# A change to a kernel

A Trainium2 kernel in raw Bass. Each change is traced through the code before it is run; then its result is given, and at the end why.

## The inputs

From the reference program:

~~~python
D_MODEL = 1024
BATCH = 1
SEQ = 256
DEPTH = 2
HEAD_DIM = 64
HGRN_WIDTH = D_MODEL // 4
HGRN_HEADS = HGRN_WIDTH // HEAD_DIM
HGRN_KEY_DIM = HEAD_DIM
HGRN_VAL_DIM = HEAD_DIM
HGRN_KEY_WIDTH = HGRN_HEADS * HGRN_KEY_DIM
HGRN_CHUNK = 64
ATTN_WIDTH = 3 * D_MODEL // 8
ATTN_HEADS = ATTN_WIDTH // HEAD_DIM
DILATED_PAIRS = ((128, 1), (512, 4), (2048, 16))
ATTN_BLOCK = 128
NUM_BUCKETS = 32
MAX_DISTANCE = 2048
SSM_WIDTH = D_MODEL - HGRN_WIDTH - ATTN_WIDTH
SSM_HEADS = SSM_WIDTH // HEAD_DIM
SSM_GROUPS = 2
SSM_STATE = 128
SSM_CONV = 4
SSM_CHUNK = 64
SSM_CONV_CH = SSM_WIDTH + 2 * SSM_GROUPS * SSM_STATE
MIX_WIDTH = HGRN_WIDTH + ATTN_WIDTH + SSM_WIDTH
IN_SIZES = (HGRN_KEY_WIDTH, HGRN_KEY_WIDTH, HGRN_WIDTH, HGRN_WIDTH, ATTN_WIDTH, ATTN_WIDTH, ATTN_WIDTH, SSM_WIDTH, SSM_CONV_CH, SSM_HEADS)
IN_COLS = 2 * HGRN_KEY_WIDTH + 2 * HGRN_WIDTH + 3 * ATTN_WIDTH + SSM_WIDTH + SSM_CONV_CH + SSM_HEADS
PEER_HEADS = 8
PEER_NKEYS = 128
PEER_DKEY = 128
def setup_inputs(seed=0):
    out = dict(first_inputs(seed))
    for name, value in second_inputs(seed + 1).items():
        if name != "x":
            out[name + "_2"] = value
    return out
def setup_inputs(seed=0):
    import zlib
    import numpy as np
    out = dict(_drawn_inputs(seed))
    spreads = {}
    factors = {'hgrn_norm_w': 6.446,
     'q_norm_w': 8.0,
     'k_norm_w': 8.0,
     'rel_bias': 3.554,
     'ssm_d': 5.503,
     'ssm_norm_w': 3.073,
     'ffn_norm_w': 8.0,
     'peer_w_query': 2.682,
     'peer_sub_keys': 2.692,
     'peer_down': 2.978,
     'peer_up': 2.681,
     'norm_mix_2': 4.598,
     'norm_ffn_2': 2.954,
     'norm_final_2': 8.21,
     'rg_conv_b_2': 3.059,
     'rg_b_a_2': 29.031,
     'rg_b_x_2': 22.028,
     'nsa_b_gate_2': 64.0,
     'nsa_pe_k_2': 64.0,
     'nsa_pe_v_2': 64.0}
    for name, (base, spread) in spreads.items():
        noise = np.random.default_rng([zlib.crc32(name.encode()), seed]).standard_normal(out[name].shape)
        drawn = base * np.exp(spread * noise) if base else spread * noise
        out[name] = jnp.asarray(drawn.astype(out[name].dtype))
    for name, factor in factors.items():
        out[name] = (out[name] * factor).astype(out[name].dtype)
    return out
~~~

## The kernel

This version passes the check below. Parts that the changes do not touch are left out, as marked.

~~~python
from contextlib import ExitStack
import numpy as np
import concourse.bass as bass
from concourse import mybir
F32 = mybir.dt.float32
U32 = mybir.dt.uint32
U8 = mybir.dt.uint8
ALU = mybir.AluOpType
ACT = mybir.ActivationFunctionType
AX = mybir.AxisListType
P = 128
T = 256
TT = T // P
D = 1024
KD = D // P
DEPTH = 2
# ... lines 17 to 27 left out
NKEYS = 128
HYBRID_BLOCKS = 11
NSA_BLOCKS = 9
RG_BLOCKS_N = 7
# ... lines 32 to 37 stand in the diff
MAX_DISTANCE = 2048
NH = 16
NG = 4
# ... lines 41 to 63 left out
CHOICE_AT = 57
KEY_BANKS = ((2, 3), (6, 7), (4, 5), (6, 7))
LATE_ROWS_AT = 48
# ... lines 67 to 73 stand in the diff
    s = slot_of(section, b)
    earlier = sum(slot_of(n, i) == s for n in range(section) for i in range(SECTION_BLOCKS[n]))
# ... lines 76 to 98 left out
class Chain:
    def __init__(self, eng, sem):
        self.eng, self.sem, self.n = eng, sem, 0
    def begin(self, sem):
        self.sem, self.n = sem, 0
    def add(self, ins):
        self.n += 1
        ins.then_inc(self.sem, 1)
    def sync(self):
        self.eng.wait_ge(self.sem, self.n)
# ... lines 109 to 111 left out
def program(nc, I, out):
    ctx = ExitStack()
    with ctx:
        def sb(n, s, d=F32):
            return ctx.enter_context(nc.sbuf_tensor(n, s, d))
        ring = sb("weight_ring", [P, SLOTS * SLOT])
        X = sb("residual", [P, TT, D])
        HT = sb("hidden_T", [P, KD, T])
# ... lines 120 to 139 left out
        bank = [ctx.enter_context(nc.psum_tensor(f"bank{i}", [P, 512], F32)) for i in range(8)]
# ... lines 141 to 194 left out
        XN = at4(TT, D)
# ... lines 196 to 239 left out
        ncol = at6(16)
# ... lines 241 to 247 left out
        mlp_more = at7(MLP_RING - 4, 2048)
        WSUM = at7(2, 4, 512)
        ASUM = at7(2, 4, P)
        act_c = at7(4, T)
# ... lines 252 to 260 stand in the diff
        YST = stat[:, 184:196]
        front_names = (
            "norm_squares norm_mean norm_root norm_scaled norm_turned norm_hidden "
            "proj_done proj_out_act proj_out_dve out_added "
# ... lines 265 to 274 left out
        section_names = "hidden_ready stream_added dve_chain".split()
# ... lines 276 to 286 left out
        S = {n: ctx.enter_context(nc.semaphore(n)) for n in front_names + "nsa_copied nsa_gates nsa_loaded nsa_query nsa_aside nsa_part_added final_out".split()}
        section_own = [{} for _ in range(DEPTH + 2)]
        for early in range(DEPTH):
            for n, first in enumerate(section_names + step_names + peer_names):
                later = (section_names + mlp_names + late_names[early].split())[n:n + 1]
                sem = ctx.enter_context(nc.semaphore("_or_".join([f"{first}_in_{early}"] + [f"{name}_in_{DEPTH + early}" for name in later])))
                section_own[early][first] = sem
                for name in later:
                    section_own[DEPTH + early][name] = sem
# ... lines 296 to 312 left out
        block = ctx.enter_context(nc.Block())
        def enter(section):
            S.update(section_own[section])
        @block.sync
        def _(sp):
            def block(n, b, load):
                s = slot_of(n, b)
                sp.dma_start(ring[:, s * SLOT:(s + 1) * SLOT], load(b)).then_inc(block_loaded[s], 16)
            def dense(n, load, loaded=SLOTS):
                for b in range(loaded, SECTION_BLOCKS[n]):
                    if b >= SLOTS:
                        sp.wait_ge(S["proj_done"], 2 * (b - SLOTS + 1) + 2 * (b == HYBRID_BLOCKS - 1))
                    block(n, b, load)
            def clear(group):
                for name in group:
                    sp.sem_clear(S[name])
            def clear_section(section):
                for sem in section_own[section].values():
                    sp.sem_clear(sem)
            def mixer_loads():
                sp.dma_start(TOEP, bass.AP(tensor=toep_dram.tensor, offset=0, ap=[[1, P], [384, AH], [1, T]])).then_inc(
# ... lines 334 to 355 stand in the diff
                    r, earlier = buffer_of(l, i), earlier_in_buffer(l, i)
                    if not earlier:
                        sp.wait_ge(S["proj_done"], 2 * last_in_slot[r // 2] + 2)
                    elif earlier[-1] < PAIRS // 2:
                        sp.wait_ge(S["hidden_ready"], 2 * (earlier[-1] + 1))
                    else:
                        sp.wait_ge(S["step_used"], earlier[-1] + 1 - PAIRS // 2)
                    sp.dma_start(ring[:, r * 2048:(r + 1) * 2048], load(i)).then_inc(S[f"step_loaded{r}"], 16)
                    if i == PAIRS // 2 + 16:
                        sp.wait_ge(S["hidden_kept"], kept(NKEYS - 1))
                        sp.wait_ge(S["gated"], GROUPS)
# ... lines 367 to 371 left out
                sp.wait_ge(S["late_gated"], NKEYS - 1 - CUT[0])
                sp.wait_ge(S["pair_added"], TILES - GBUF)
                for b in range(SLOTS):
                    if b:
                        sp.wait_ge(S["step_used"], PAIRS // 2 - 4 + 2 * b)
# ... lines 377 to 380 left out
            sp.dma_start(X[:, 0, :], x[:, 0, :]).then_inc(rows_loaded[0], 16)
            sp.dma_start(X[:, 1, :], x[:, 1, :]).then_inc(rows_loaded[1], 16)
            sp.dma_start(ident[:], I["c_ident"]).then_inc(first_loaded, 16)
            block(0, 0, hybrid_block[0])
            for dst, name in ((lball, "lower_bounds_in"), (arena[:, 30300:31324].rearrange("p (l t) -> p l t", t=P), "c_masks"),
                              (causal, "c_causal"), (anti, "c_anti"), (iota, "c_iota")):
                sp.dma_start(dst[:], I[name]).then_inc(const_loaded, 16)
            sp.dma_start(arena[0:NUM_BUCKETS + 1, 31600:31600 + AH], I["rel_bias_aug"]).then_inc(const_loaded, 16)
            sp.dma_start(arena[0:NUM_BUCKETS + 1, 31700:31700 + 384], I["c_bucket"]).then_inc(const_loaded, 16)
            sp.wait_ge(block_loaded[0], 16)
            block(0, 1, hybrid_block[0])
            block(0, 2, hybrid_block[0])
            sp.wait_ge(bias_ready, 1)
            sp.dma_start(toep_dram, arena[0:AH, 32200:32200 + 384]).then_inc(bias_stored, 16)
            sp.wait_ge(bias_stored, 16)
# ... lines 396 to 400 left out
            sp.wait_ge(S["back_turned"], TT)
# ... lines 402 to 405 left out
            sp.wait_ge(S["back_turned"], TT)
            enter(2)
            for dst, name in ((ncol, "cols_nsa"), (nrow, "rows_nsa"), (ZC[:, :, 2, 0:32], "pe_nsa"), (W2, "w2_nsa"), (dcon, "c_distance"),
                              (valid, "c_valid")):
                src = I[name].partition_broadcast(P) if name == "rows_nsa" else I[name]
                sp.dma_start(dst, src).then_inc(S["nsa_loaded"], 16)
# ... lines 412 to 417 left out
            for tt in range(TT):
                sp.wait_ge(S["final_out"], tt + 1)
                sp.dma_start(y[:, tt, :], XN[:, tt, :]).then_inc(out_stored, 16)
            sp.wait_ge(out_stored, 16 * TT)
        @block.tensor
        def _(pe):
            mm = nc.tensor.matmul
# ... lines 425 to 440 stand in the diff
            def turn_rows(src, turned):
                for tt in range(TT):
                    for kq in range(2):
                        for k in range(4):
                            last = turn(bank[tt * 2 + kq][:, k * P:(k + 1) * P],
                                        src[:, tt, (kq * 4 + k) * P:(kq * 4 + k + 1) * P])
                        last.then_inc(turned, 1)
            def blk(b):
                s = slot_of(section[0], b)
                pe.wait_ge(block_loaded[s], 16 * loads_until(section[0], b))
                if b >= 2:
                    pe.wait_ge(S["proj_out_act"], b - 1)
                    pe.wait_ge(S["proj_out_dve"], b - 1)
                return ring[:, s * SLOT:(s + 1) * SLOT].rearrange("p (k n) -> p k n", k=KD)
            def rows(b, src, n=512, between={}):
                w = blk(b)
                for tt in range(TT):
                    for k in range(KD):
                        last = mm(bank[4 + 2 * (b % 2) + tt][:, 0:n], src[:, k, tt * P:(tt + 1) * P], w[:, k, 0:n],
# ... lines 460 to 462 left out
                    last.then_inc(S["proj_done"], 1)
            def out_rows(first):
                w = [blk(first), blk(first + 1)]
                for tt in range(TT):
                    for c in range(2):
# ... lines 468 to 470 left out
                        last.then_inc(S["proj_done"], 1)
            def out_halves(first, src, ready):
                w = [blk(first), blk(first + 1)]
                for k0 in (0, KD // 2):
                    pe.wait_ge(ready, k0 + KD // 2)
                    for tt in range(TT):
                        for c in range(2):
                            for k in range(k0, k0 + KD // 2):
                                last = mm(bank[4 + 2 * ((first + c) % 2) + tt][:], src[:, k, tt * P:(tt + 1) * P], w[c][:, k, :],
                                          start=k == 0, stop=k == KD - 1)
                            if k0:
                                last.then_inc(S["proj_done"], 1)
            def columns(b, tiles=4, small=0, between={}):
                w = blk(b)
                for j in range(tiles + bool(small)):
                    m = P if j < tiles else small
                    for k in range(KD):
                        last = mm(bank[4 + 2 * (b % 2) + j // 2][0:m, (j % 2) * T:(j % 2 + 1) * T],
                                  w[:, k, j * P:j * P + m], HT[:, k, :], start=k == 0, stop=k == KD - 1)
                        if k < KD - 1 and (j, k) in between:
# ... lines 491 to 531 stand in the diff
            for _ in range(16):
                mm(bank[5][:, 0:P], pick8[:], pick8[:], start=True, stop=True)
            pe.wait_ge(first_loaded, 16)
            def hybrid(l):
                subk = subks[:, l, :]
                norm(0, 5 if l else None)
                def level(lv):
                    pe.wait_ge(S["level_qk"], lv + 1)
                    if lv == 0:
                        pe.wait_ge(S["proj_out_act"], 1)
# ... lines 542 to 555 left out
                def hgrn_product():
                    pe.wait_ge(S["level_kept"], 9)
                    pe.wait_ge(S["proj_out_act"], 4)
# ... lines 559 to 698 left out
                w_out = [blk(7), blk(8)]
# ... lines 700 to 708 left out
                out_part(1, 0, early)
                pe.wait_ge(S["mix_T"], 5)
# ... lines 711 to 717 stand in the diff
                    if m == 0:
                        pe.wait_ge(params_loaded, 80)
# ... lines 720 to 722 left out
                    for h in range(4):
                        for c in range(2):
                            last = mm(bank[KEY_BANKS[m][c]][:, h * P:(h + 1) * P],
                                      QT[64 * c:64 * c + 64, h0 + h, tt * P:(tt + 1) * P], subk[64 * c:64 * c + 64, :],
# ... lines 727 to 733 stand in the diff
                def token_rows():
                    pe.wait_ge(S["scores_copied"], 8)
                    pe.wait_ge(S["rows_repeated"], 2)
                    for n in range(2):
                        for k in range(KD):
                            last = turn(bank[4 + 2 * n + k // 4][:, (k % 4) * P:(k % 4 + 1) * P], REPEATED[:, n, k, :])
                    last.then_inc(S["pair_rows"], 1)
                def hidden(s):
# ... lines 742 to 748 left out
                    for k in range(KD):
                        last = mm(bank[s % 3][:, 0:DT_TOK], w[:, k * P:(k + 1) * P], HT[:, k, 0:DT_TOK],
                                  start=k == 0, stop=k == KD - 1)
                    last.then_inc(S["hidden_ready"], 1)
# ... lines 753 to 816 left out
                pe.sem_inc(S["down_done"], 1)
# ... lines 818 to 830 left out
            norm(0, 5)
            columns(0, between=hidden_last(0))
            for b in (1, 2):
                columns(b)
            w = blk(3)
# ... lines 836 to 846 left out
                    last.then_inc(S["rg_gates"], 1)
            pe.wait_ge(S["rg_gates"], KD)
# ... lines 849 to 860 stand in the diff
                    for k in range(KD):
                        mm(bank[b - 1][:, tt * 256:(tt + 1) * 256], HT[:, k, tt * P:(tt + 1) * P], w[:, k, 256:512],
                           start=k == 0, stop=k == KD - 1)
                for n in range(2):
                    for k in range(KD):
                        last = mm(bank[4 + 2 * (b % 2) + n][:, 0:T], w[:, k, n * P:(n + 1) * P], HT[:, k, :],
                                  start=k == 0, stop=k == KD - 1)
                    last.then_inc(S["proj_done"], 1)
            rows(3, HT, 48)
            w1 = blk(4).rearrange("p k n -> p (k n)").rearrange("p (w r n) -> p w r n", w=2, r=32)
            pe.wait_ge(S["nsa_loaded"], 16 * 6)
# ... lines 872 to 879 left out
            def cmp_taken():
                pe.wait_ge(S["cmp_hidden"], 4)
                pe.sem_inc(S["proj_done"], 2)
# ... lines 883 to 890 left out
            def nsa_scores(n, br):
                if n or br:
                    pe.wait_ge(S["nsa_biased"], 4 * n + 2 * br)
                if br == 0:
                    if n < 2:
                        pe.wait_ge(S["proj_out_act"], 6)
# ... lines 897 to 934 left out
                    pe.sem_inc(S["proj_done"], 2)
# ... lines 936 to 996 left out
            for c in range(2):
                out_part(0, c, (KD - 1,), out_bank(0, c), False, True).then_inc(S["proj_done"], 1)
# ... lines 999 to 1005 stand in the diff
            for l in range(DEPTH):
                enter(l)
                pool.wait_ge(S["norm_hidden"], 8)
                for n, (t0, t1) in enumerate(((GT0, T), (GT1, GT0))):
                    tokens, times = t1 - t0, P // (t1 - t0)
                    nc.gpsimd.tensor_copy(REPEATED[:, n].rearrange("p k (r t) -> p k r t", t=tokens),
                                          HT[:, :, t0:t1].unsqueeze(2).broadcast_to([P, KD, times, tokens])).then_inc(
# ... lines 1013 to 1055 left out
                    gather(j)
            for section in range(DEPTH, DEPTH + 2):
                enter(section)
# ... lines 1059 to 1069 stand in the diff
            def norm(count, added=None):
                for tt in range(TT):
                    for c in range(2):
                        if added is None:
                            act.wait_ge(rows_loaded[tt], 16)
                        else:
                            act.wait_ge(added, 2 * tt + c + 1)
                        A(JUNK[:, tt, c * 512:(c + 1) * 512], X[:, tt, c * 512:(c + 1) * 512], ACT.Square,
                          accum_out=SST[:, 16 + 2 * tt + c:17 + 2 * tt + c]).then_inc(S["norm_squares"], 1)
                    act.wait_ge(S["norm_mean"], count * TT + tt + 1)
                    A(SST[:, 4 + tt:5 + tt], SST[:, 2 + tt:3 + tt], ACT.Sqrt).then_inc(S["norm_root"], 1)
# ... lines 1081 to 1088 stand in the diff
            act.dma_start(pcols[:], I["cols_h"].rearrange("l p c -> p l c")).then_inc(cols_loaded, 16)
            for l in range(DEPTH):
                act.dma_start(prows[:, l, :], I["rows_h"][l].partition_broadcast(P)).then_inc(params_loaded, 16)
# ... lines 1092 to 1096 left out
            def hybrid(l):
                pdt = pdts[:, l, :]
                norm(0, section_own[l - 1]["stream_added"] if l else None)
# ... lines 1100 to 1103 left out
                act.wait_ge(S["proj_done"], 2)
# ... lines 1105 to 1119 left out
                act.wait_ge(S["proj_out_act"], 4)
# ... lines 1121 to 1132 left out
                act.wait_ge(S["proj_out_act"], 7)
# ... lines 1134 to 1191 left out
                def pair(j):
# ... lines 1193 to 1196 left out
                    A(cpair[:, u:u + 1], cpair[:, u:u + 1], ACT.Copy, scale=picked[:, 1, j:j + 1]).then_inc(S["pair_weight"], 1)
                j = 0
                for s in range(HALF):
# ... lines 1200 to 1207 left out
                    if s == CHOICE_AT:
                        for w in range(3):
                            act.wait_ge(S["choice_turned"], w + 1)
                            A(IT[:, w, :], bank[3 + w][:, 0:DT_TOK], ACT.Copy).then_inc(S["choice_T"], 1)
# ... lines 1212 to 1230 left out
                while j < TILES:
                    if j == LATE_ROWS_PAIR:
                        act.wait_ge(S["pair_rows"], 6)
                        for q in range(2):
                            A(GX[0:TILES2, 0, q * 512:(q + 1) * 512], bank[2 + q][0:TILES2, :], ACT.Copy).then_inc(S["pair_rows"], 1)
                    if j == LATE_ROWS_PAIR + 14:
                        act.wait_ge(S["pair_rows"], 9)
                        for q in range(2):
                            A(GX[:, 0, q * 512:(q + 1) * 512], bank[2 + q][:], ACT.Copy).then_inc(S["pair_rows"], 1)
# ... lines 1240 to 1243 left out
                for q in range(2):
                    A(OT[:, 2 * q:2 * q + 2, :].rearrange("p a b -> p (a b)"), bank[4 + q][:, 0:2 * DT_TOK], ACT.Copy).then_inc(
                        S["down_copied"], 1)
            def stream_act():
                for i in range(STEPS_MLP):
                    act.wait_ge(S["hidden_ready"], i + 1)
                    if i >= 2:
# ... lines 1251 to 1257 stand in the diff
            enter(DEPTH)
            norm(0, section_own[DEPTH - 1]["stream_added"])
            act.wait_ge(S["dt_bent"], 1)
            A(rt[:, 1, :], rt[:, 0, :], ACT.Exp).then_inc(S["dt_exp"], 1)
            act.sem_inc(S["proj_out_act"], 2)
            def gelu_half(b, tiles):
                for half in range(2):
                    act.wait_ge(S["proj_done"], 2 * b + 1 + half)
                    last = A(YG[:, tiles + 2 * half:tiles + 2 * half + 2, :].rearrange("p a b -> p (a b)"),
                             bank[4 + 2 * (b % 2) + half][:], ACT.Gelu_apprx_tanh)
                last.then_inc(S["proj_out_act"], 1)
            gelu_half(2, 0)
            act.wait_ge(S["rg_half"], 1)
            for c in range(KD):
                act.wait_ge(S["rg_gates"], c + 1)
                for g, dst in enumerate((RG_R, RG_I)):
                    A(dst[:, c, :], bank[c % 4][:, g * T:(g + 1) * T], ACT.Sigmoid,
# ... lines 1275 to 1277 left out
            act.sem_inc(S["proj_out_act"], 1)
# ... lines 1279 to 1288 left out
            for b in (1, 2):
                act.wait_ge(S["proj_done"], 2 * b + 1)
                A(VS[:, b - 1, :, :, 0:HD].rearrange("p t g d -> p (t g) d"), bank[b - 1][:].rearrange("p (n d) -> p n d", d=HD), ACT.Copy)
                A((KS[:, 0, :] if b == 1 else KW[:, 0, NC:NC + T]), bank[4 + 2 * (b % 2)][:, 0:T], ACT.Copy).then_inc(
# ... lines 1293 to 1296 left out
            act.sem_inc(S["proj_out_act"], 1)
# ... lines 1298 to 1304 left out
            act.sem_inc(S["proj_out_act"], 1)
# ... lines 1306 to 1320 left out
            def heads_T(k):
                act.wait_ge(S["mix_turned"], k + 1)
                A(OAT[:, k, :], bank[3][:, 0:T], ACT.Copy).then_inc(S["mix_T"], 1)
            nsa_probs(0)
            nsa_probs(1)
            for p in range(NH // 2):
# ... lines 1327 to 1333 left out
                if p < 4:
                    act.wait_ge(S["nsa_aside"], p + 1)
                    A(Q8[:, 4 + p, :], bank[2][:, 0:T], ACT.Copy, scale=HD ** -0.5).then_inc(S["nsa_query"], 1)
                if p == 3:
                    act.wait_ge(S["nsa_query"], 4)
                    act.sem_inc(S["proj_out_act"], 1)
# ... lines 1340 to 1345 left out
        def _(dve):
            V = nc.vector
            chain = Chain(dve, section_own[0]["dve_chain"])
            link, add, sync = chain.link, chain.add, chain.sync
            def bc(ap, shape):
                return ap.broadcast_to(shape)
            def norm_rows(count, tt, weights=None):
                half = SST[:, 16 + 2 * tt:18 + 2 * tt]
                dve.wait_ge(S["norm_squares"], 4 * count + 2 * tt + 1)
                link(V.tensor_scalar(SST[:, tt:tt + 1], half[:, 0:1], 1.0 / D, EPS, ALU.mult, ALU.add))
                dve.wait_ge(S["norm_squares"], 4 * count + 2 * tt + 2)
                V.scalar_tensor_tensor(SST[:, 2 + tt:3 + tt], half[:, 1:2], 1.0 / D, SST[:, tt:tt + 1], ALU.mult, ALU.add).then_inc(
                    S["norm_mean"], 1)
                dve.wait_ge(S["norm_root"], TT * count + tt + 1)
                link(V.reciprocal(SST[:, 6 + tt:7 + tt], SST[:, 4 + tt:5 + tt]))
                if weights is not None:
                    V.scalar_tensor_tensor(XN[:, tt, :], X[:, tt, :], SST[:, 6 + tt:7 + tt], weights, ALU.mult, ALU.mult).then_inc(
                        S["final_out"], 1)
                    return
                for kq in range(2):
                    V.tensor_scalar(XN[:, tt, kq * 512:(kq + 1) * 512], X[:, tt, kq * 512:(kq + 1) * 512], SST[:, 6 + tt:7 + tt], None,
                                    ALU.mult).then_inc(S["norm_scaled"], 1)
# ... lines 1368 to 1395 stand in the diff
            def log1p_exp(x, e, r, z, z2, p, done):
                link(V.tensor_scalar(r, e, 2.0, None, ALU.add))
# ... lines 1398 to 1405 left out
                link(V.scalar_tensor_tensor(done, x, 0.0, p, ALU.max, ALU.add))
            V.memset(stat[:, 253:254], 1.0).then_inc(one_ready, 1)
            V.memset(pick8[:], 0.0).then_inc(one_ready, 1)
            def hybrid(l):
# ... lines 1410 to 1412 left out
                norm(0, pcol[:, 0:8])
                if l == 0:
# ... lines 1415 to 1420 left out
                    V.tensor_tensor(lball[:], lball[:], bc(lo.unsqueeze(1), [P, DEPTH, 2]), ALU.subtract).then_inc(bounds_done, 1)
# ... lines 1422 to 1432 left out
                    V.tensor_copy(pick8[:].rearrange("p (a b) -> p a b", b=8), ident[:, 0:8].unsqueeze(1).broadcast_to([P, 16, 8])).then_inc(
                        bounds_done, 1)
                    dve.wait_ge(bounds_done, 10)
                    V.tensor_reduce(fold[:, 120:128], ident[:].rearrange("p (a b) -> p b a", b=8), AX.X, ALU.add).then_inc(bounds_done, 1)
# ... lines 1437 to 1448 left out
                dve.sem_inc(S["proj_out_dve"], 1)
# ... lines 1450 to 1701 left out
                def choose(n, tile):
# ... lines 1703 to 1754 left out
                    for c, (pf, key) in enumerate(((PAF, N1), (PBF, N2))):
# ... lines 1756 to 1758 left out
                        done = 3 * n + c + 1
# ... lines 1760 to 1788 left out
                dve.sem_inc(S["pack_ready"], 1)
# ... lines 1790 to 1793 left out
                dve.sem_inc(S["routing_done"], 1)
# ... lines 1795 to 1828 left out
                for tt in range(TT):
                    dve.wait_ge(S["back_turned"], tt + 1)
                    for q in range(2):
                        V.tensor_tensor(X[:, tt, q * 512:(q + 1) * 512], X[:, tt, q * 512:(q + 1) * 512], bank[2 * tt + q][:],
                                        ALU.add).then_inc(S["stream_added"], 1)
            def stream_dve():
                for p in range(MLP_PAIRS):
                    i, j = 2 * p, 2 * p + 1
                    b = [mlp_buffer(n)[:, D + c * 512:D + (c + 1) * 512] for n in (i, j) for c in range(2)]
                    a = [act_c[:, n % 4, tt * P:(tt + 1) * P] for tt in range(TT) for n in (i, j)]
                    asum, wsum = ASUM[:, p % 2], WSUM[:, p % 2]
# ... lines 1840 to 1846 stand in the diff
                    V.tensor_tensor(wsum[:, 1, :], b[3], wsum[:, 0, :], ALU.subtract).then_inc(S["combined"], 1)
                    dve.wait_ge(S["combined"], 8 * p + 3)
                    V.tensor_tensor(wsum[:, 3, :], b[2], wsum[:, 1, :], ALU.subtract).then_inc(S["combined"], 1)
                    for n in (i, j):
                        dve.wait_ge(S["hidden_act"], n + 1)
# ... lines 1852 to 1854 left out
                    V.tensor_tensor(asum[:, 0, :], a[2], a[3], ALU.add).then_inc(S["combined"], 1)
                    V.tensor_tensor(asum[:, 2, :], a[0], a[2], ALU.subtract).then_inc(S["combined"], 1)
                    dve.wait_ge(S["combined"], 8 * p + 5)
                    V.tensor_tensor(asum[:, 1, :], asum[:, 0, :], a[0], ALU.subtract).then_inc(S["combined"], 1)
                    dve.wait_ge(S["combined"], 8 * p + 7)
                    V.tensor_tensor(asum[:, 3, :], a[1], asum[:, 1, :], ALU.subtract).then_inc(S["combined"], 1)
# ... lines 1861 to 1885 stand in the diff
                hybrid(l)
            enter(DEPTH)
            chain.begin(S["dve_chain"])
# ... lines 1889 to 1891 left out
            norm(0, rcol[:, 0:8])
            rw = rcol[:, 16:48].rearrange("p (c j) -> p c j", j=4)
            for n in range(4):
                b, half = n // 2, n % 2
                dve.wait_ge(S["proj_done"], n + 1)
# ... lines 1897 to 1907 left out
                dve.sem_inc(S["conv_done"], 1)
                if half:
                    dve.sem_inc(S["proj_out_dve"], 1)
# ... lines 1911 to 1914 left out
            dve.sem_inc(S["proj_out_dve"], 3)
# ... lines 1916 to 1926 left out
            def states(q):
# ... lines 1928 to 1932 left out
                dve.wait_ge(S["proj_out_act"], (3, 5)[q])
# ... lines 1934 to 1940 left out
            link(V.reciprocal(rec[1], rec[1]))
            decays(1)
# ... lines 1943 to 1955 stand in the diff
                V.tensor_copy((KS[:, 1, :] if b == 1 else KW[:, 1, NC:NC + T]), bank[5 + 2 * (b % 2)][:, 0:T]).then_inc(
                    S["proj_out_dve"], 1)
            for tt in range(TT):
                dve.wait_ge(S["proj_done"], 7 + tt)
                V.tensor_tensor(GATE[:, tt, :], bank[6 + tt][:, 0:48], nrow[:, 0:48], ALU.add).then_inc(S["nsa_gates"], 1)
            dve.wait_ge(S["nsa_gates"], 2)
            dve.sem_inc(S["proj_out_dve"], 1)
# ... lines 1963 to 1967 left out
            dve.sem_inc(S["cmp_biased"], 1)
# ... lines 1969 to 1971 left out
            add(V.tensor_tensor(GV[:, :, 4:6], g4[:, :, 0, :], bc(valid.unsqueeze(1), [P, NH, 2]), ALU.mult))
# ... lines 1973 to 1977 left out
            dve.sem_inc(S["cmp_copied"], 1)
            dve.sem_inc(S["proj_out_dve"], 1)
# ... lines 1980 to 1997 left out
            def nsa_combine(h):
# ... lines 1999 to 2003 left out
                V.tensor_tensor(cm, o[:, :, 0:HD], bc(r.unsqueeze(2), [P, 6, HD]), ALU.mult).then_inc(S["nsa_copied"], 1)
                dve.wait_ge(S["nsa_copied"], h + 1)
                V.tensor_reduce(OA[:, :, h * HD:(h + 1) * HD], cm.rearrange("p (b t) d -> p t d b", t=2), AX.X, ALU.add).then_inc(
# ... lines 2007 to 2012 left out
            dve.wait_ge(S["proj_done"], 12)
            V.tensor_scalar(Q8[:, 2:4, :].rearrange("p a b -> p (a b)"), bank[7][:], HD ** -0.5, None, ALU.mult).then_inc(S["proj_out_dve"], 1)
            dve.sem_inc(S["proj_out_dve"], 1)
            for p in range(NH // 2):
# ... lines 2017 to 2029 left out
                if p >= 4:
                    tt, c = (p - 4) // 2, p % 2
                    dve.wait_ge(S["nsa_aside"], p + 1)
                    V.tensor_tensor(X[:, tt, c * 512:(c + 1) * 512], X[:, tt, c * 512:(c + 1) * 512], bank[2][:], ALU.add).then_inc(
                        S["nsa_part_added"], 1)
# ... lines 2035 to 2040 stand in the diff
    exact = NUM_BUCKETS // 2
    d = np.maximum(dist, 1).astype(np.float32)
    large = exact + (np.log(d / exact) / np.log(MAX_DISTANCE / exact) * (NUM_BUCKETS - exact)).astype(np.int32)
# ... lines 2044 to 2085 left out
def layouts(a):
# ... lines 2087 to 2100 left out
    up = a["peer_up"].reshape(DEPTH, NKEYS, NKEYS, D).transpose(0, 2, 1, 3)
    pairs = lambda v: v.reshape(DEPTH, NKEYS // 2, 2, P, D).transpose(0, 1, 3, 2, 4).reshape(DEPTH, NKEYS // 2, P, 2 * D)
# ... lines 2103 to 2122 left out
    up = a["mlp_w_up_2"].reshape(2, KD, P, f, P).transpose(0, 3, 2, 1, 4).reshape(2, f, P, D)
# ... lines 2124 to 2135 left out
~~~

## The check

Each version is built for the chip and then run in the instruction-level simulator with its race detector on. The run must end, and the outputs must be finite and agree with the reference within bounds. A version can fail by a data race, a semaphore race, a deadlock, NaN or inf, wrong values, a read of memory that it has not written, or a refusal by the build. The simulator fills memory that was never written with NaN and refuses most reads of bytes that still belong to an earlier tile. The race detector takes semaphore waits and drains, with what follows from them, as order. Queue order serves between TensorE's matmuls and transposes, except in the row-tile case below; on another engine it does not order a compute instruction's write after an earlier compute instruction's read, whatever the distance. It also counts as data races, when nothing orders them, two engines on one PSUM bank and 32-partition quadrant, reads included; two matmuls from different row tiles of one tiling mode into one bank and quadrant; and two Pool instructions in which different Q7 cores both read or both write the same 16 partitions, the cores being counted from each operand's start partition. A wait on an engine's compute instruction covers its earlier compute instructions. Most reads of SBUF or PSUM bytes last written under another tensor's name are refused, padding included.

## Change 1, to the kernel above

~~~diff
--- before.py
+++ after.py
@@ -32,6 +32,8 @@
 STEPS_MLP = 32
 MLP_PAIRS = STEPS_MLP // 2
 MLP_RING = 8
+MLP_FIRST = 2
+MLP_LAST_ORDER = (0, 1, 2, 4, 5, 3, 6)
 RING = 4
 NEG = -1.0e30
 NUM_BUCKETS = 32
@@ -67,7 +69,7 @@
 LATE_ROWS_PAIR = 70
 PAIRS = NKEYS
 SECTION_BLOCKS = (HYBRID_BLOCKS, HYBRID_BLOCKS, RG_BLOCKS_N, NSA_BLOCKS)
-SLOT_ORDER = ((0, 1, 2), (2, 1, 0), (2, 1, 0), (0, 1, 2))
+SLOT_ORDER = ((0, 1, 2), (2, 1, 0), (2, 1, 0), (1, 2, 0))
 def slot_of(section, b):
     return SLOT_ORDER[section][b % SLOTS]
 def loads_until(section, b):
@@ -252,9 +254,12 @@
         act_g = at7(2, T)
         OUT1, OUT2 = at7(512), at7(3, 512)
         assert at7.at <= 24576
-        hidden_bank = lambda i: bank[(0, 7, 6)[i] if i < 3 else 0]
+        hidden_bank = lambda i: bank[(0, 7, 4)[i] if i < 3 else 0]
+        product_bank = lambda n: bank[(1, 2, 3, 6, 5, 4, 7)[n]]
+        def mlp_loaded(i):
+            return S[f"mlp_loaded{(i + MLP_FIRST) % MLP_RING}"]
         def mlp_buffer(i):
-            r = i % MLP_RING
+            r = (i + MLP_FIRST) % MLP_RING
             return ring[:, r * 2048:(r + 1) * 2048] if r < 4 else mlp_more[:, r - 4, :]
         SST = stat[:, 0:24]
         HST = stat[:, 160:184]
@@ -334,22 +339,25 @@
                     S["toeplitz_loaded"], 16)
                 sp.dma_start(sel[0:SH, :, :], I["c_sel"]).then_inc(S["sel_loaded"], 16)
             def stream(n, load, ahead=None):
-                sp.wait_ge(S["proj_done"], 2 * SECTION_BLOCKS[n])
+                sp.wait_ge(S["proj_done"], 2 * SECTION_BLOCKS[n] - 4)
                 for i in range(STEPS_MLP):
+                    if i == 2:
+                        sp.wait_ge(S["proj_done"], 2 * SECTION_BLOCKS[n])
                     if i >= MLP_RING:
                         sp.wait_ge(S["pair_used"], (i - MLP_RING) // 2 + 1)
-                    sp.dma_start(mlp_buffer(i), load(i)).then_inc(S[f"mlp_loaded{i % MLP_RING}"], 16)
+                    sp.dma_start(mlp_buffer(i), load(i)).then_inc(mlp_loaded(i), 16)
                     if ahead and i == MLP_RING:
                         sp.wait_ge(S["hidden_ready"], 1)
                         sp.wait_ge(S["hidden_act"], 1)
                         sp.wait_ge(S["hidden_gated"], 1)
                         clear(front_names)
                         clear_section(n - 1)
-                        block(n + 1, 2, ahead)
+                        block(n + 1, 1, ahead)
                 if ahead:
-                    for b in range(2):
-                        sp.wait_ge(S["pair_used"], MLP_PAIRS - 3 + b)
-                        block(n + 1, b, ahead)
+                    sp.wait_ge(S["pair_used"], MLP_PAIRS - 3)
+                    block(n + 1, 0, ahead)
+                    sp.wait_ge(S["product_done"], 7)
+                    block(n + 1, 2, ahead)
             def peer(l, load, ahead):
                 last_in_slot = {slot_of(l, b): b for b in range(HYBRID_BLOCKS)}
                 for i in range(PAIRS):
@@ -425,16 +433,18 @@
             section = [0]
             def turn(o, i, n=P):
                 return nc.tensor.transpose(o, i, ident[0:n, 0:n])
+            def norm_tile(count, tt):
+                for kq in range(2):
+                    pe.wait_ge(S["norm_scaled"], 4 * count + 2 * tt + kq + 1)
+                    for k in range(4):
+                        last = turn(bank[tt * 2 + kq][:, k * P:(k + 1) * P],
+                                    XN[:, tt, (kq * 4 + k) * P:(kq * 4 + k + 1) * P])
+                    last.then_inc(S["norm_turned"], 1)
             def norm(count, spare=1):
                 for _ in range(0 if spare is None else 12):
                     mm(bank[spare][:, 0:P], ident[:], ident[:], start=True, stop=True)
                 for tt in range(TT):
-                    for kq in range(2):
-                        pe.wait_ge(S["norm_scaled"], 4 * count + 2 * tt + kq + 1)
-                        for k in range(4):
-                            last = turn(bank[tt * 2 + kq][:, k * P:(k + 1) * P],
-                                        XN[:, tt, (kq * 4 + k) * P:(kq * 4 + k + 1) * P])
-                        last.then_inc(S["norm_turned"], 1)
+                    norm_tile(count, tt)
             def hidden_last(count):
                 pe.wait_ge(S["norm_hidden"], 4 * count + 3)
                 return {(0, 3): lambda: pe.wait_ge(S["norm_hidden"], 4 * count + 4)}
@@ -491,41 +501,62 @@
                             between[j, k]()
                     if j % 2:
                         last.then_inc(S["proj_done"], 1)
+            def columns_by_tile(b, count):
+                w = blk(b)
+                for tt in range(TT):
+                    norm_tile(count, tt)
+                    for j in range(4):
+                        for k in range(KD):
+                            if j == 0 and k % 4 == 0:
+                                pe.wait_ge(S["norm_hidden"], 4 * count + 2 * tt + k // 4 + 1)
+                            last = mm(bank[4 + 2 * (b % 2) + j // 2][:, (j % 2) * T + tt * P:(j % 2) * T + (tt + 1) * P],
+                                      w[:, k, j * P:(j + 1) * P], HT[:, k, tt * P:(tt + 1) * P], start=k == 0, stop=k == KD - 1)
+                        if tt and j % 2:
+                            last.then_inc(S["proj_done"], 1)
             def stream():
                 def up(i):
-                    pe.wait_ge(S[f"mlp_loaded{i % MLP_RING}"], 16 * (i // MLP_RING + 1))
-                    if i >= 3:
-                        pe.wait_ge(S["hidden_act"], i)
+                    pe.wait_ge(mlp_loaded(i), 16 * (i // MLP_RING + 1))
+                    pe.wait_ge(S["hidden_act"], i)
                     w = mlp_buffer(i)
-                    if i == 0:
-                        pe.wait_ge(S["norm_hidden"], 7)
                     for k in range(KD):
-                        if i == 0 and k == KD // 2:
-                            pe.wait_ge(S["norm_hidden"], 8)
                         last = mm(hidden_bank(i)[:, 0:T], w[:, k * P:(k + 1) * P], HT[:, k, :],
                                   start=k == 0, stop=k == KD - 1)
                     last.then_inc(S["hidden_ready"], 1)
+                def first_ups():
+                    for tt in range(TT):
+                        norm_tile(1, tt)
+                        for i in range(3):
+                            pe.wait_ge(mlp_loaded(i), 16)
+                            if i == 1 and tt == 0:
+                                pe.wait_ge(S["out_added"], 4)
+                            w = mlp_buffer(i)
+                            for k in range(KD):
+                                if i == 0 and k % 4 == 0:
+                                    pe.wait_ge(S["norm_hidden"], 4 + 2 * tt + k // 4 + 1)
+                                last = mm(hidden_bank(i)[:, tt * P:(tt + 1) * P], w[:, k * P:(k + 1) * P], HT[:, k, tt * P:(tt + 1) * P],
+                                          start=k == 0, stop=k == KD - 1)
+                            if tt:
+                                last.then_inc(S["hidden_ready"], 1)
                 def products(p):
                     a = [act_c[:, (2 * p + j) % 4, tt * P:(tt + 1) * P] for tt in range(TT) for j in range(2)]
                     b = [mlp_buffer(2 * p + j)[:, D + c * 512:D + (c + 1) * 512] for j in range(2) for c in range(2)]
                     asum, wsum = ASUM[:, p % 2], WSUM[:, p % 2]
+                    pairs = ((a[0], b[0]), (asum[:, 1, :], wsum[:, 1, :]), (asum[:, 0, :], wsum[:, 0, :]), (asum[:, 2, :], wsum[:, 2, :]),
+                             (a[1], b[2]), (asum[:, 3, :], b[3]), (a[3], wsum[:, 3, :]))
                     pe.wait_ge(S["hidden_gated"], 2 * p + 2)
-                    for n, (lhs, rhs) in enumerate(((a[0], b[0]), (asum[:, 1, :], wsum[:, 1, :]), (asum[:, 0, :], wsum[:, 0, :]),
-                                                    (asum[:, 2, :], wsum[:, 2, :]), (a[1], b[2]), (asum[:, 3, :], b[3]),
-                                                    (a[3], wsum[:, 3, :]))):
+                    for n in range(7) if p < MLP_PAIRS - 1 else MLP_LAST_ORDER:
                         if n == 1:
                             pe.wait_ge(S["combined"], 8 * (p + 1))
                         if n == 4 and p + 1 < MLP_PAIRS:
                             up(2 * p + 3)
-                        last = mm(bank[1 + n][:], lhs, rhs, start=p == 0, stop=p == MLP_PAIRS - 1)
+                        last = mm(product_bank(n)[:], *pairs[n], start=p == 0, stop=p == MLP_PAIRS - 1)
                         if p == MLP_PAIRS - 1:
                             last.then_inc(S["product_done"], 1)
                     if p < MLP_PAIRS - 1:
                         last.then_inc(S["pair_used"], 1)
-                up(0)
-                up(1)
+                first_ups()
                 for p in range(MLP_PAIRS):
-                    if p + 1 < MLP_PAIRS:
+                    if 0 < p < MLP_PAIRS - 1:
                         up(2 * p + 2)
                     products(p)
             pe.wait_ge(one_ready, 2)
@@ -711,7 +742,6 @@
                 for tt in range(TT):
                     for c in range(2):
                         out_part(tt, c, (2, 3, 4)).then_inc(S["proj_done"], 1)
-                norm(1)
                 def keys(m):
                     pe.wait_ge(S["proj_out_act"], 10 if m == 0 else 11)
                     pe.wait_ge(S["proj_out_dve"], 10 if m == 0 else 11)
@@ -727,7 +757,7 @@
                                       start=True, stop=True)
                             if h == 3:
                                 last.then_inc(S["key_scores"], 1)
-                columns(9, between=hidden_last(1))
+                columns_by_tile(9, 1)
                 columns(10, between={(0, 3): lambda: keys(0)})
                 peer(l, keys)
             def peer(l, keys):
@@ -849,12 +879,11 @@
             pe.sem_inc(S["proj_done"], 2)
             columns(4)
             out_halves(5, RG_Y, S["rg_state"])
-            norm(1)
             stream()
             section[0] = DEPTH + 1
             enter(DEPTH + 1)
-            norm(0, 0)
-            columns(0, between=hidden_last(0))
+            pe.wait_ge(section_own[DEPTH]["stream_added"], 2)
+            columns_by_tile(0, 0)
             for b in (1, 2):
                 w = blk(b)
                 for tt in range(TT):
@@ -999,7 +1028,6 @@
             out_part(1, 1, late, out_bank(1, 1), True, False)
             for c in range(2):
                 out_part(1, c, (KD - 1,), out_bank(1, c), False, True).then_inc(S["proj_done"], 1)
-            norm(1)
             stream()
         @block.gpsimd
         def _(pool):
@@ -1059,11 +1087,10 @@
                 x = [X[:, tt, c * 512:(c + 1) * 512] for tt in range(TT) for c in range(2)]
                 pool.wait_ge(S["hidden_act"], STEPS_MLP + 1)
                 nc.gpsimd.tensor_tensor(x[0], x[0], OUT1, ALU.add).then_inc(S["out_summed"], 1)
+                pool.wait_ge(S["out_parts"], 1)
+                nc.gpsimd.tensor_tensor(x[2], x[2], OUT2[:, 0, :], ALU.add).then_inc(S["out_summed"], 1)
                 pool.wait_ge(S["out_parts"], 2)
                 nc.gpsimd.tensor_tensor(x[3], x[3], OUT2[:, 1, :], ALU.add).then_inc(S["out_summed"], 1)
-                nc.gpsimd.tensor_tensor(x[1], x[1], OUT2[:, 1, :], ALU.add).then_inc(S["out_summed"], 1)
-                pool.wait_ge(S["out_parts"], 3)
-                nc.gpsimd.tensor_tensor(x[2], x[2], OUT2[:, 2, :], ALU.add).then_inc(S["out_summed"], 1)
         @block.scalar
         def _(act):
             A = nc.scalar.activation
@@ -1081,8 +1108,9 @@
             def root_ahead():
                 A(stat[:, 254:255], stat[:, 253:254], ACT.Sqrt)
             def norm_added():
+                act.wait_ge(S["out_added"], 1)
+                act.sem_inc(S["proj_out_act"], 2)
                 norm(1, S["out_added"])
-                act.sem_inc(S["proj_out_act"], 2)
             def out_half(b, dst, half=0, **kw):
                 act.wait_ge(S["proj_done"], 2 * b + 1 + half)
                 A(dst, bank[4 + 2 * (b % 2) + half][:, 0:dst.free_size()], ACT.Copy, **kw).then_inc(S["proj_out_act"], 1)
@@ -1251,7 +1279,7 @@
                         act.wait_ge(S["hidden_gated"], i - 1)
                     A(act_g[:, i % 2, :], hidden_bank(i)[:, 0:T], ACT.Relu).then_inc(S["hidden_act"], 1)
                 act.wait_ge(S["product_done"], 1)
-                A(OUT1, bank[1][:], ACT.Copy).then_inc(S["hidden_act"], 1)
+                A(OUT1, product_bank(0)[:], ACT.Copy).then_inc(S["hidden_act"], 1)
             for l in range(DEPTH):
                 enter(l)
                 hybrid(l)
@@ -1368,28 +1396,26 @@
             def norm(count, weights):
                 for tt in range(TT):
                     norm_rows(count, tt)
-                turned_out(S["norm_turned"], S["norm_hidden"], 4 * count, weights)
+                for tt in range(TT):
+                    turned_out(count, tt, weights)
             def norm_added(first, weights):
                 for tt in range(TT):
                     for c in range(2):
                         dve.wait_ge(S["proj_done"], 2 * first + 2 * tt + c + 1)
                         V.tensor_tensor(X[:, tt, c * 512:(c + 1) * 512], X[:, tt, c * 512:(c + 1) * 512],
                                         bank[4 + 2 * ((first + c) % 2) + tt][:], ALU.add).then_inc(S["out_added"], 1)
-                    norm_rows(1, tt)
+                    if tt == 0:
+                        norm_rows(1, 0)
                 dve.wait_ge(S["out_added"], 4)
                 dve.sem_inc(S["proj_out_dve"], 2)
-                turned_out(S["norm_turned"], S["norm_hidden"], 4, weights)
-            def turned_out(turned, done, base, weights=None):
-                for n in range(4):
-                    tt, kq = n // 2, n % 2
-                    dve.wait_ge(turned, base + n + 1)
-                    dst = HT[:, kq * 4:kq * 4 + 4, tt * P:(tt + 1) * P]
-                    src = bank[n][:].rearrange("p (k t) -> p k t", k=4)
-                    if weights is None:
-                        V.tensor_copy(dst, src).then_inc(done, 1)
-                    else:
-                        V.tensor_tensor(dst, src, bc(weights[:, kq * 4:kq * 4 + 4].unsqueeze(2), [P, 4, P]),
-                                        ALU.mult).then_inc(done, 1)
+                turned_out(1, 0, weights)
+                norm_rows(1, 1)
+                turned_out(1, 1, weights)
+            def turned_out(count, tt, weights):
+                for kq in range(2):
+                    dve.wait_ge(S["norm_turned"], 4 * count + 2 * tt + kq + 1)
+                    V.tensor_tensor(HT[:, kq * 4:kq * 4 + 4, tt * P:(tt + 1) * P], bank[2 * tt + kq][:].rearrange("p (k t) -> p k t", k=4),
+                                    bc(weights[:, kq * 4:kq * 4 + 4].unsqueeze(2), [P, 4, P]), ALU.mult).then_inc(S["norm_hidden"], 1)
             def out_half(b, dst):
                 dve.wait_ge(S["proj_done"], 2 * b + 2)
                 V.tensor_copy(dst, bank[5 + 2 * (b % 2)][:, 0:dst.free_size()]).then_inc(S["proj_out_dve"], 1)
@@ -1840,7 +1866,7 @@
                     if p >= 2:
                         dve.wait_ge(S["pair_used"], p - 1)
                     for n in (i, j):
-                        dve.wait_ge(S[f"mlp_loaded{n % MLP_RING}"], 16 * (n // MLP_RING + 1))
+                        dve.wait_ge(mlp_loaded(n), 16 * (n // MLP_RING + 1))
                     V.tensor_tensor(wsum[:, 0, :], b[1], b[0], ALU.subtract).then_inc(S["combined"], 1)
                     V.tensor_tensor(wsum[:, 2, :], b[3], b[1], ALU.subtract).then_inc(S["combined"], 1)
                     dve.wait_ge(S["combined"], 8 * p + 1)
@@ -1861,25 +1887,31 @@
                 x = [X[:, tt, c * 512:(c + 1) * 512] for tt in range(TT) for c in range(2)]
                 dve.wait_ge(S["hidden_act"], STEPS_MLP + 1)
                 dve.wait_ge(S["product_done"], 2)
-                V.tensor_tensor(OUT2[:, 0, :], bank[2][:], OUT1, ALU.add).then_inc(S["out_parts"], 1)
+                V.tensor_tensor(OUT2[:, 0, :], product_bank(1)[:], OUT1, ALU.add).then_inc(S["out_parts"], 1)
                 dve.wait_ge(S["out_parts"], 1)
                 dve.wait_ge(S["product_done"], 3)
-                V.tensor_tensor(OUT2[:, 1, :], bank[3][:], OUT2[:, 0, :], ALU.add).then_inc(S["out_parts"], 1)
+                V.tensor_tensor(OUT2[:, 1, :], product_bank(2)[:], OUT2[:, 0, :], ALU.add).then_inc(S["out_parts"], 1)
+                dve.wait_ge(S["out_parts"], 2)
+                V.tensor_tensor(x[1], x[1], OUT2[:, 1, :], ALU.add).then_inc(S["out_parts"], 1)
                 dve.wait_ge(S["product_done"], 4)
-                V.tensor_tensor(OUT2[:, 2, :], bank[4][:], OUT2[:, 0, :], ALU.add).then_inc(S["out_parts"], 1)
+                dve.wait_ge(S["out_summed"], 1)
+                V.tensor_tensor(x[0], x[0], product_bank(4)[:], ALU.add).then_inc(S["stream_added"], 1)
+                dve.wait_ge(S["product_done"], 5)
+                dve.wait_ge(S["out_parts"], 3)
+                dve.wait_ge(S["stream_added"], 1)
+                V.tensor_tensor(x[1], x[1], product_bank(5)[:], ALU.add).then_inc(S["stream_added"], 1)
+                dve.wait_ge(S["product_done"], 6)
                 dve.wait_ge(S["out_summed"], 2)
-                add(V.tensor_tensor(x[3], x[3], bank[4][:], ALU.add))
-                dve.wait_ge(S["product_done"], 5)
-                V.tensor_tensor(x[0], x[0], bank[5][:], ALU.add).then_inc(S["stream_added"], 1)
-                dve.wait_ge(S["product_done"], 6)
+                V.tensor_tensor(x[2], x[2], product_bank(3)[:], ALU.add).then_inc(S["out_parts"], 1)
+            def second_tile():
+                x = [X[:, 1, c * 512:(c + 1) * 512] for c in range(2)]
+                dve.wait_ge(S["product_done"], 7)
+                dve.wait_ge(S["out_parts"], 4)
+                dve.wait_ge(S["stream_added"], 2)
+                V.tensor_tensor(x[0], x[0], product_bank(6)[:], ALU.add).then_inc(S["stream_added"], 1)
                 dve.wait_ge(S["out_summed"], 3)
-                V.tensor_tensor(x[1], x[1], bank[6][:], ALU.add).then_inc(S["stream_added"], 1)
-                dve.wait_ge(S["product_done"], 7)
-                dve.wait_ge(S["out_summed"], 4)
-                sync()
-                dve.wait_ge(S["stream_added"], 2)
-                dve.sem_inc(S["stream_added"], 1)
-                V.tensor_tensor(x[2], x[2], bank[7][:], ALU.add).then_inc(S["stream_added"], 1)
+                dve.wait_ge(S["stream_added"], 3)
+                V.tensor_tensor(x[1], x[1], product_bank(3)[:], ALU.add).then_inc(S["stream_added"], 1)
             for l in range(DEPTH):
                 enter(l)
                 chain.begin(S["dve_chain"])
@@ -1943,13 +1975,18 @@
             states(1)
             norm_added(5, rcol[:, 8:16])
             stream_dve()
+            chain.begin(section_own[DEPTH + 1]["dve_chain"])
+            dve.wait_ge(S["nsa_loaded"], 16 * 6)
+            norm_rows(0, 0)
+            turned_out(0, 0, ncol[:, 0:8])
+            second_tile()
             enter(DEPTH + 1)
-            chain.begin(S["dve_chain"])
-            dve.wait_ge(S["nsa_loaded"], 16 * 6)
+            norm_rows(0, 1)
+            turned_out(0, 1, ncol[:, 0:8])
             add(V.memset(ZC[:, :, 2, 32:T], 0.0))
             add(V.memset(VS[:, :, :, :, HD:HD + 1].rearrange("p b t g d -> p (b t g) d"), 1.0))
             add(V.memset(VC[0:NC, :, HD:HD + 1], 1.0))
-            norm(0, ncol[:, 0:8])
+            sync()
             out_half(0, ZC[:, 1, 0:2, :].rearrange("p a b -> p (a b)"))
             for b in (1, 2):
                 dve.wait_ge(S["proj_done"], 2 * b + 2)
@@ -2035,6 +2072,7 @@
             nsa_combine(NH - 1)
             norm_added(7, ncol[:, 8:16])
             stream_dve()
+            second_tile()
             for tt in range(TT):
                 norm_rows(2, tt, nrow[:, 48:48 + D])
 def t5_bucket(dist):
~~~

### Trace

1. Hunks in order.
- Constants: `MLP_FIRST = 2`, `MLP_LAST_ORDER`, section 3 slots (1,2,0).
- Banks and buffers: third hidden bank 6→4; `product_bank` = 1,2,3,6,5,4,7; the MLP buffer index is shifted by 2.
- SP `stream`: starts four `proj_done` counts earlier; ahead blocks load in order 1, 0, 2.
- PE: `norm_tile`, `columns_by_tile` (banks 4..7, HT), `first_ups`, last-pair order, removed `norm(1)` calls, `stream_added` wait.
- Pool: three X adds instead of four.
- ACT: `proj_out_act` raised earlier; OUT1 read through `product_bank(0)`.
- DVE: `turned_out` per tile, `norm_rows(1, 1)` later, new final sums, `second_tile`, section 3 start reordered.

2. Buffer map. r = (i+2)%8, so i=0,1 give r=2,3 = ring 4096..8191. `block` and `rearrange(... k=KD)` with 512 columns give SLOT = 4096, so this is slot 1. i=2..5 are `mlp_more`; i=6,7 are slot 0; i=8 is r=2 again. Load number i//8+1 on each r still matches `16 * (i // MLP_RING + 1)`.

3. Is slot 1 free when loads 0 and 1 start? Section 2 waits for 10. Its order (2,1,0) puts block 4 in slot 1, blocks 5 and 6 in slots 0 and 2. `columns(4)` brings the count to 10 by increments on its matmuls, so block 4 has been read. Section 3 waits for 14: blocks 0,3,6 use slot 1, blocks 7 and 8 use slots 2 and 0. Fourteen counts block 6, whose count is `pe.sem_inc(S["proj_done"], 2)` at line 935. A `sem_inc` is not a completion signal by the Trainium skill's PSUM page. The lines just before that one are left out; the two printed neighbours wait first (`cmp_hidden` 4, `rg_gates` KD). ACT likewise waits for `nsa_query` 4 before counting block 6. No printed line shows a fault; this remains an uncertainty.

4. Ahead loads. Block 1 of section 3 goes to slot 2, last used by block 6 of section 2, finished at 14. Block 0 goes to slot 1: last MLP users i=24,25, pair 12, and `pair_used` 13 covers pairs 0..12. Block 2 goes to slot 0: i=30,31, pair 15, and `product_done` 7 covers all seven products. DVE's reads precede PE's `combined` wait. Closed.

5. SP's clear at i=8. `hidden_ready` 1 now comes at tt=1, i=0, after PE passed every `norm_hidden` wait and the `out_added` 4 wait (i=1, tt=0). `hidden_act` 1 and `hidden_gated` 1 cover ACT and DVE. All front increments have landed. Section 3's shared semaphores are those of section 1, cleared here; DVE's first section 3 chain increment follows `mlp_loaded(31)`, issued after the clear.

6. `first_ups`, tt=0. Transposes go to banks 0,1. DVE reads bank 0 first and raises `norm_hidden` to 5; PE waits for 5 and writes bank 0; at k=4 it waits for 6. Banks 7 and 4 held output projections; `out_added` 4 comes before i=1. At tt=1, banks 2,3 are transposed and 7 and 8 are awaited. `start` at tt=1 clears bits only, after the tt=0 sums are finished, so those data stay. HT halves are disjoint in columns.

7. Can it lock? DVE: four X adds with `norm_rows(1,0)` between, then `out_added` 4, the `sem_inc`, `turned_out(1,0)`, `norm_rows(1,1)`, `turned_out(1,1)`. PE needs `norm_scaled` 5, 6, then `norm_hidden` 5, 6, then `out_added` 4, then `norm_scaled` 7. Each comes before anything DVE awaits from PE that PE issues only behind its own wait for it. `columns_by_tile(9, 1)` calls `blk(9)` first: it needs `proj_out_dve` 8, raised before `turned_out`, and ACT's count, raised after `out_added` 1. No cycle.

8. Does ACT's early `sem_inc` of 2 meet a wait too soon? With six landed it would reach 8. But `out_added` 1 follows output matmuls that come after `blk(8)`, which waits for 7 (in section 2, `blk(6)` waits for 5). For section 3 the fetch of the output blocks is left out; `blk` itself has that wait. Bank reuse is guarded by `proj_out_dve`, raised after `out_added` 4.

9. Steady stream. p=0: products use banks 1,2,3,6; `up(3)` at n=4 waits for `hidden_act` 3, so ACT has read hidden 2 in bank 4; n=5 then writes bank 4. n=6 writes bank 7, whose hidden 1 is covered by `hidden_gated` 2. p=1: `up(4)`, `up(5)`; p=14: `up(30)`, `up(31)`; p=15: none. Every hidden is made once.

10. Last pair: order 0,1,2,4,5,3,6 gives `product_done` 4=n4, 5=n5, 6=n3, 7=n6. The old sums were x0=OUT1+n4, x1=OUT2_1+n5, x2=n3+OUT2_0+n6, x3=OUT2_1+n3. The new ones hold the same terms. Pool's counts: 1=x0, 2=x2, 3=x3; DVE waits for 1, 2 and 3 before those adds. `out_parts` 3 and 4 order DVE's own x1 and x2 rewrites. `stream_added` increments are serialised by waits. Each VectorE add has at most one PSUM input.

11. Section 3 start. PE waits for section 2's `stream_added` 2: OUT1 (bank 1), n1 and n2 (banks 2,3), n4 and n5 (banks 5,4) have been read. Transposes into 0,1 and block 0 into 4,5 are then free. Banks 6,7 hold n3 and n6 until `second_tile`; block 1 writes them only after `norm_hidden` 4, which follows `norm_rows(0,1)`, which follows ACT's wait for `stream_added` 4. Closed.

12. Deadlock there? DVE's `turned_out(0,0)` needs PE's `norm_tile(0,0)`, which needs `stream_added` 2, block 0 and `norm_scaled` 2. ACT's tile 0 needs counts 1,2 only. Then `second_tile` needs `product_done` 7 and `out_summed` 3, both already in motion. It runs before `enter(DEPTH + 1)`, hence with section 2's semaphores; front names are common, and the chain is begun explicitly on section 3's.

13. Does writing XN tile 0 now race with product n6's operands or Pool's OUT2 read? The layout offsets are partly left out. `assert at7.at <= 24576` bounds that layout, and MLP loads already ran beside the earlier norm; no overlap is printed.

14. The memsets moved behind the norm; the added `sync()` precedes `out_half(0, ...)`, so `proj_out_dve` 1, awaited by `blk(2)`, covers ZC, VS and VC. `ncol` is read after `nsa_loaded` 96. Old-style `turned_out` callers: none in the printed lines. The final `second_tile()` uses section 3's names, before `norm_rows(2, tt, ...)`.

15. No fault is met on printed lines. The riskiest new access is block 0's columns into banks 4,5 while DVE still has tile 1 to finish; `pe.wait_ge(section_own[DEPTH]["stream_added"], 2)` closes it. The residue is the unseen guard before line 935 and the XN offset. The forecast is a pass.

Verdict before the run: it passes the check (chance of passing: 80 in 100).

### Result

The version passed the check. It also gave the right result on a Trainium2 chip.

## Why change 1 passed

A near version failed with a data race:

~~~text
PsumBankConflict: PSUM bank conflict (core 0): DVE READ(bank4) and the earlier PE WRITE(bank4) both use PSUM bank 4, partitions 0-31, and nothing orders them: the earlier instruction is PE instruction #6294 and engine DVE is only synchronized with PE instructions through #6289.
Prior Instruction I-8768 :  PE Matmult wait:S[norm_hidden]>=2 out=[dt.float32@bank4_set:[[512, 128], [1, 128]]] in=[dt.float32@hidden_T_set+1024:[[2048, 128], [1, 128]], dt.float32@weight_ring_set+6144:[[12288, 128], [1, 128]]] start_tensor_calc=False stop_tensor_calc=False tile_size=(128, 128) tile_position=(0, 0) 
[cut]
~~~

From that version to this one (the hunks that bear on the fault; one other is left out):

~~~diff
--- before.py
+++ after.py
@@ -255,5 +255,6 @@
         OUT1, OUT2 = at7(512), at7(3, 512)
         assert at7.at <= 24576
-        hidden_bank = lambda i: bank[(0, 7, 6)[i] if i < 3 else 0]
+        hidden_bank = lambda i: bank[(0, 7, 4)[i] if i < 3 else 0]
+        product_bank = lambda n: bank[(1, 2, 3, 6, 5, 4, 7)[n]]
         def mlp_loaded(i):
             return S[f"mlp_loaded{(i + MLP_FIRST) % MLP_RING}"]
@@ -549,5 +550,5 @@
                         if n == 4 and p + 1 < MLP_PAIRS:
                             up(2 * p + 3)
-                        last = mm(bank[1 + n][:], *pairs[n], start=p == 0, stop=p == MLP_PAIRS - 1)
+                        last = mm(product_bank(n)[:], *pairs[n], start=p == 0, stop=p == MLP_PAIRS - 1)
                         if p == MLP_PAIRS - 1:
                             last.then_inc(S["product_done"], 1)
@@ -1887,20 +1888,20 @@
                 dve.wait_ge(S["hidden_act"], STEPS_MLP + 1)
                 dve.wait_ge(S["product_done"], 2)
-                V.tensor_tensor(OUT2[:, 0, :], bank[2][:], OUT1, ALU.add).then_inc(S["out_parts"], 1)
+                V.tensor_tensor(OUT2[:, 0, :], product_bank(1)[:], OUT1, ALU.add).then_inc(S["out_parts"], 1)
                 dve.wait_ge(S["out_parts"], 1)
                 dve.wait_ge(S["product_done"], 3)
-                V.tensor_tensor(OUT2[:, 1, :], bank[3][:], OUT2[:, 0, :], ALU.add).then_inc(S["out_parts"], 1)
+                V.tensor_tensor(OUT2[:, 1, :], product_bank(2)[:], OUT2[:, 0, :], ALU.add).then_inc(S["out_parts"], 1)
                 dve.wait_ge(S["out_parts"], 2)
                 V.tensor_tensor(x[1], x[1], OUT2[:, 1, :], ALU.add).then_inc(S["out_parts"], 1)
                 dve.wait_ge(S["product_done"], 4)
                 dve.wait_ge(S["out_summed"], 1)
-                V.tensor_tensor(x[0], x[0], bank[5][:], ALU.add).then_inc(S["stream_added"], 1)
+                V.tensor_tensor(x[0], x[0], product_bank(4)[:], ALU.add).then_inc(S["stream_added"], 1)
                 dve.wait_ge(S["product_done"], 5)
                 dve.wait_ge(S["out_parts"], 3)
                 dve.wait_ge(S["stream_added"], 1)
-                V.tensor_tensor(x[1], x[1], bank[6][:], ALU.add).then_inc(S["stream_added"], 1)
+                V.tensor_tensor(x[1], x[1], product_bank(5)[:], ALU.add).then_inc(S["stream_added"], 1)
                 dve.wait_ge(S["product_done"], 6)
                 dve.wait_ge(S["out_summed"], 2)
-                V.tensor_tensor(x[2], x[2], bank[4][:], ALU.add).then_inc(S["out_parts"], 1)
+                V.tensor_tensor(x[2], x[2], product_bank(3)[:], ALU.add).then_inc(S["out_parts"], 1)
             def second_tile():
                 x = [X[:, 1, c * 512:(c + 1) * 512] for c in range(2)]
@@ -1908,8 +1909,8 @@
                 dve.wait_ge(S["out_parts"], 4)
                 dve.wait_ge(S["stream_added"], 2)
-                V.tensor_tensor(x[0], x[0], bank[7][:], ALU.add).then_inc(S["stream_added"], 1)
+                V.tensor_tensor(x[0], x[0], product_bank(6)[:], ALU.add).then_inc(S["stream_added"], 1)
                 dve.wait_ge(S["out_summed"], 3)
                 dve.wait_ge(S["stream_added"], 3)
-                V.tensor_tensor(x[1], x[1], bank[4][:], ALU.add).then_inc(S["stream_added"], 1)
+                V.tensor_tensor(x[1], x[1], product_bank(3)[:], ALU.add).then_inc(S["stream_added"], 1)
             for l in range(DEPTH):
                 enter(l)
~~~

The easiest place to break is the start of section 3. `columns_by_tile(0, 0)` writes banks 4 and 5 for token tile 0 while DVE has yet to run `second_tile()`. PE is held by `pe.wait_ge(section_own[DEPTH]["stream_added"], 2)` and then by `norm_scaled` and `norm_hidden` up to 2, none of which follows `second_tile()`, so everything summed there must lie outside the banks it overwrites first.

`product_bank` does this. Products 4 and 5 sit in banks 5 and 4 and are read by the two adds that bring `stream_added` to 2. Products 3 and 6 sit in banks 6 and 7. Block 1 writes those only after PE has waited for `norm_hidden` 4, which follows `norm_rows(0, 1)` and so `second_tile()`.

The near version used `bank[1 + n]`, which put product 3 in bank 4, still read in `second_tile()` by `x[1], x[1], bank[4][:]`. The message's matmul waits for `norm_hidden` 2 and reads hidden_T+1024 and weight_ring+6144: block 0, j = 0, k = 4 in slot 1. The DVE instruction is cut, but the read must be that late add: DVE's bank reads before `turned_out(0, 0)` are ordered by the matmul's own wait for `norm_hidden` 2, and `second_tile()` is all that DVE runs before `norm_rows(0, 1)`.

`hidden_bank(2)` moves from 6 to 4 along with this. Product 3 precedes `up(3)`, whose wait for `hidden_act` 3 frees hidden 2; product 5, now in bank 4, follows it. The PSUM page and the message forbid unordered access by two engines to one bank and quadrant.

The trace in hindsight. The forecast was right. Step 11 decided it: `stream_added` 2 covers banks 4 and 5, and `norm_hidden` 4 protects banks 6 and 7. Step 9 closed the matching move of hidden 2. The near version's message confirms the hazard that step 15 named as riskiest. Step 3's reading of the `sem_inc` as block 6's count, with its guard, and step 13's XN placement rested on left-out lines; step 8 left section 3's output-block fetch unseen. The simulator pass shows no race from them in this program, and the chip run gave right values, which does not prove those guards.

To carry over. When a consumer is released after only part of a set of PSUM results has been read, check that every result read later lies in a bank the released matmuls do not write until a further wait, and that any bank exchanged for this is free at its new first write.
